# A change to a kernel

A Trainium2 kernel in raw Bass. Each change is traced through the code before it is run; then its result is given, and at the end why.

## The inputs

From the reference program:

~~~python
D_MODEL = 1024
BATCH = 1
SEQ = 256
DEPTH = 4
CHUNK = 64
N_MIXERS = 3
HEAD_DIM = 64
N_HEADS = D_MODEL // HEAD_DIM
FOX_BLOCK = 128
B_LEFT_CHUNKS = 8
REL_CLIP = 128
C_KV_HEADS = N_HEADS // 8
C_GROUP = N_HEADS // C_KV_HEADS
C_WINDOW = 128
C_LEFT_CHUNKS = C_WINDOW // CHUNK - 1
ROPE_THETA = 10000.0
D_FF = 2816
CONV_WIDTH = 3
PLE_DIM = 256
EPS = 1e-6
FORGET_BIAS = 4.0
N_A = (DEPTH + 2) // 3
N_B = (DEPTH + 1) // 3
N_C = DEPTH // 3
kernel_name = "hybrid_streaming_fox_relpos_swa_convffn"
_drawn_inputs = setup_inputs
def setup_inputs(seed: int = 0) -> dict:
    key = jax.random.key(seed)
    ks = jax.random.split(key, 24)
    f32 = jnp.float32
    D = D_MODEL
    nrm = lambda k, shape, s: jax.random.normal(k, shape, f32) * s
    gain = lambda k, shape: 1.0 + 0.05 * jax.random.normal(k, shape, f32)
    c_cols = D + 2 * C_KV_HEADS * HEAD_DIM
    return {
        "x": nrm(ks[0], (BATCH, SEQ, D), 1.0),
        "p": nrm(ks[1], (DEPTH, BATCH, SEQ, PLE_DIM), 1.0),
        "attn_norm": gain(ks[2], (DEPTH, D)),
        "w_in_a": nrm(ks[3], (N_A, D, 3 * D + N_HEADS), D ** -0.5),
        "b_f": FORGET_BIAS + 0.5 * jax.random.normal(ks[4], (N_A, N_HEADS), f32),
        "qn_a": gain(ks[5], (N_A, HEAD_DIM)),
        "kn_a": gain(ks[6], (N_A, HEAD_DIM)),
        "w_in_b": nrm(ks[7], (N_B, D, 3 * D), D ** -0.5),
        "rel_bias": nrm(ks[8], (N_B, 2 * REL_CLIP + 1, N_HEADS), 0.5),
        "qn_b": gain(ks[9], (N_B, HEAD_DIM)),
        "kn_b": gain(ks[10], (N_B, HEAD_DIM)),
        "w_in_c": nrm(ks[11], (N_C, D, c_cols), D ** -0.5),
        "sinks": nrm(ks[12], (N_C, N_HEADS), 0.5),
        "qn_c": gain(ks[13], (N_C, HEAD_DIM)),
        "kn_c": gain(ks[14], (N_C, HEAD_DIM)),
        "w_o": nrm(ks[15], (DEPTH, D, D), D ** -0.5),
        "ffn_norm": gain(ks[16], (DEPTH, D)),
        "w_up": nrm(ks[17], (DEPTH, D, 2 * D_FF), D ** -0.5),
        "conv_w": nrm(ks[18], (DEPTH, CONV_WIDTH, 2 * D_FF), CONV_WIDTH ** -0.5),
        "conv_b": nrm(ks[19], (DEPTH, 2 * D_FF), 0.01),
        "w_down": nrm(ks[20], (DEPTH, D_FF, D), D_FF ** -0.5),
        "ple_norm": gain(ks[21], (DEPTH, D)),
        "w_ple_gate": nrm(ks[22], (DEPTH, D, D), D ** -0.5),
        "w_ple_proj": nrm(ks[23], (DEPTH, PLE_DIM, D), PLE_DIM ** -0.5),
    }
def setup_inputs(seed=0):
    import zlib
    import numpy as np
    out = dict(_drawn_inputs(seed))
    spreads = {}
    factors = {'qn_a': 3.612,
     'kn_a': 4.14,
     'qn_b': 8.0,
     'kn_b': 8.0,
     'sinks': 8.0,
     'qn_c': 8.0,
     'kn_c': 8.0,
     'conv_b': 4.768,
     'ple_norm': 3.917}
    for name, (base, spread) in spreads.items():
        noise = np.random.default_rng([zlib.crc32(name.encode()), seed]).standard_normal(out[name].shape)
        drawn = base * np.exp(spread * noise) if base else spread * noise
        out[name] = __import__('jax').numpy.asarray(drawn.astype(out[name].dtype))
    for name, factor in factors.items():
        out[name] = (out[name] * factor).astype(out[name].dtype)
    return out
~~~

## The kernel

This version passes the check below. Parts that the changes do not touch are left out, as marked.

~~~python
from contextlib import ExitStack
import concourse.bass as bass
from concourse import mybir
import numpy as np
F32 = mybir.dt.float32
F32R = mybir.dt.float32r
ALU = mybir.AluOpType
ACT = mybir.ActivationFunctionType
AX = mybir.AxisListType
P = 128
D = 1024
SEQ = 256
DEPTH = 4
TT = SEQ // P
KC = D // P
HEADS = 16
# ... lines 17 to 23 left out
FOX, REL, SWA = 0, 1, 2
MIXER = [i % 3 for i in range(DEPTH)]
# ... lines 26 to 35 left out
for _m in MIXER:
# ... lines 37 to 51 left out
FIRST_BLOCK = [sum(len(BLOCKS[m]) for m in MIXER[:i]) for i in range(DEPTH)]
ITEMS = {m: [s for s in SEQUENCE[m] if b[s[0]][0] != "v"] for m, b in BLOCKS.items()}
VS = {m: [s for s in SEQUENCE[m] if "v" in b[s[0]][0]] for m, b in BLOCKS.items()}
FIRST_ITEM = [sum(len(ITEMS[m]) for m in MIXER[:i]) for i in range(DEPTH)]
FIRST_V = [sum(len(VS[m]) for m in MIXER[:i]) for i in range(DEPTH)]
# ... lines 57 to 59 left out
PAIRS = HEADS // 2
# ... lines 61 to 66 left out
STEP_ITEMS = {FOX: {1: (6, 7)}, REL: {1: (6, 7)}, SWA: {2: (4,), 3: (5,)}}
RSTD_ORDER = {FOX: range(8), REL: range(8), SWA: (0, 2, 1, 3, 4, 5)}
STEP_O = {FOX: {6: ((0, 0),), 7: ((1, 0),), 8: ((0, 1), (1, 1))},
          SWA: {6: ((0, 0),), 8: ((1, 0), (0, 1)), 9: ((1, 1),), 10: ((2, 0),)}}
STEP_O[REL] = STEP_O[FOX]
O_TAIL = {FOX: ((2, 0), (2, 1), (3, 0), (3, 1)), SWA: ((2, 1), (3, 0), (3, 1))}
O_TAIL[REL] = O_TAIL[FOX]
BEFORE_STEP_V = {FOX: {2: (1,)}, REL: {2: (1,)}, SWA: {}}
# ... lines 75 to 81 stand in the diff
    return len(BLOCKS[m]) - 1
def item_heads(m, block):
    return 2 if BLOCKS[m][block][0] == "kv" else 8
def pieces(m):
    return [(i, g, t) for i in range(2, len(BLOCKS[m])) for g in range(BLOCKS[m][i][2]) for t in range(TT)]
class Chain:
    def __init__(self, engine, sem):
        self.engine, self.sem, self.n = engine, sem, 0
    def inc(self, ins):
        ins.then_inc(self.sem, 1)
        self.n += 1
    def wait(self):
        self.engine.wait_ge(self.sem, self.n)
def over_units(engine, first, count, body, peel=False):
# ... lines 96 to 109 left out
def trunk(nc, weights, x_in, p_in, gains, smalls, gainT_in, bf_in, conv, wf_in, rel_in, ident_in, consts_in, out):
    with ExitStack() as ctx:
        sb = lambda name, shape, dt=F32, c=ctx: c.enter_context(nc.sbuf_tensor(name, shape, dt))
# ... lines 113 to 131 left out
        p_hi = sb("p_hi", [P, 2, SEQ], F32R)
        p_lo = sb("p_lo", [P, 2, SEQ], F32R)
# ... lines 134 to 139 left out
        den = sb("den", [P, 2, HEADS])
        esink = sb("esink", [P, 2, HEADS])
        bf = sb("bf", [HEADS, 2])
        sel = sb("sel", [P, HEADS], F32R)
        cum = sb("cum", [P, SEQ], F32R)
        with ExitStack() as ffn:
            gT_hi = sb("gT_hi", [P, FC, SEQ], F32R, ffn)
            gT_lo = sb("gT_lo", [P, FC, SEQ], F32R, ffn)
            gate_c = sb("gate_c", [P, 2, SEQ], F32, ffn)
# ... lines 149 to 155 stand in the diff
        kT_lo = sb("kT_lo", [P, HEADS // 2, SEQ], F32R)
        v_hi = sb("v_hi", [P, TT, D], F32R)
        v_lo = sb("v_lo", [P, TT, D], F32R)
        pT_hi = sb("pT_hi", [P, 2, 2, 3 * P], F32R)
        pT_lo = sb("pT_lo", [P, 2, 2, 3 * P], F32R)
        qn = sb("qn", [P, 3, 512])
        with ExitStack() as only_fox:
            fz = sb("fz", [HEADS, SEQ], F32, only_fox)
            fe = sb("fe", [HEADS, SEQ], F32, only_fox)
            fmin = sb("fmin", [HEADS, SEQ], F32, only_fox)
        with ExitStack() as only_swa:
            rope_c = sb("rope_c", [P, 512], F32, only_swa)
            rope_s = sb("rope_s", [P, 2, 512], F32, only_swa)
            qr = sb("qr", [P, TT, HEADS], F32, only_swa)
# ... lines 170 to 175 stand in the diff
        sc_tok = tok_row[:, 512:512 + 4 * 3 * P].rearrange("p (b n) -> p b n", b=4)
        sc_gain = gain[:, 0:2 * 3 * P].rearrange("p (b n) -> p b n", b=2)
        def sc(m, h):
            slot = h % SC[m]
            return sc_tok[:, slot, :] if slot < 4 else sc_gain[:, slot - 4, :]
        bank = [ctx.enter_context(nc.psum_tensor(f"bank{i}", [P, 512], F32)) for i in range(8)]
        acc, aux = bank[:4], bank[4:]
# ... lines 183 to 196 left out
        def rstd_count(L, i):
            return FIRST_ITEM[L] + RSTD_ORDER[MIXER[L]].index(i) + 1
# ... lines 199 to 218 left out
        p_landed = sem("p_landed")
# ... lines 220 to 258 left out
        p_ready = sem("p_ready")
        rden_ready = sem("rden_ready")
# ... lines 261 to 270 left out
        esink_ready = sem("esink_ready")
# ... lines 272 to 279 left out
        ps_hi = sem("ps_hi")
        ps_ready = sem("ps_ready")
# ... lines 282 to 294 left out
        def wait_block(engine, L, i, t):
            if t == 0:
                engine.wait_ge(in_done, FIRST_BLOCK[L] + i + 1)
            else:
                engine.wait_ge(unit_used, FIRST_IN[L] + sum(b[2] for b in BLOCKS[MIXER[L]][:i + 1]))
# ... lines 300 to 308 left out
        def item_gain(L, i):
            which = 0 if BLOCKS[MIXER[L]][ITEMS[MIXER[L]][i][0]][0] == "q" else 1
# ... lines 311 to 313 left out
        def _(sp):
# ... lines 315 to 329 left out
            for t in range(TT):
                for b in range(2):
                    c = slice(b * 512, (b + 1) * 512)
# ... lines 333 to 337 left out
        def _(act):
            own = Chain(act, act_own)
            def split_hi(u, slot, half, first=False, halves=(0, 1)):
                for q in halves:
# ... lines 342 to 345 left out
                    nc.scalar.activation(w_hi[:, slot, q * HALF:(q + 1) * HALF], w_raw[:, raw, :], ACT.Copy).then_inc(hi_ready, 1)
            def split_next(u):
                if u + RING < UNITS:
                    split_hi(u + RING, u % RING, half_of(u + RING))
            def split_half(first, j):
                u = first + j // 2 + RING
                split_hi(u, u % RING, half_of(u), halves=(j % 2,))
            def split_looped(u, slot, half, k):
                split_hi(u + RING, slot, lambda q: (half(q)[0], half(q)[1] + 2 * RING // RAW))
            def square(n, t):
                for b in range(2):
                    c = slice(b * 512, (b + 1) * 512)
# ... lines 358 to 364 left out
            def round_hT(n, t):
                for b in range(2):
                    act.wait_ge(tr_done, 4 * n + 2 * t + b + 1)
                    nc.scalar.activation(hT_hi[:, 4 * b:4 * b + 4, t * P:(t + 1) * P],
                                         row_bank(n, t, b)[:, :].rearrange("p (c s) -> p c s", c=4),
                                         ACT.Copy).then_inc(hT_hi_ready, 1)
# ... lines 371 to 375 left out
            def norm(n, units, before=None, between=None):
                units = list(units)
                if before:
                    before(0)
                    split_half(units[0], 0)
                    square(n, 0)
                    split_half(units[0], 1)
# ... lines 383 to 406 left out
            round_hT(0, 1)
            split_hi(3, 3, half_of(3), first=True)
            act.wait_ge(small_landed, 80)
            nc.scalar.activation(wf_hi[:], wf_raw[:], ACT.Copy).then_inc(wf_hi_ready, 1)
            nc.scalar.activation(nsink[:], sink, ACT.Copy, scale=-1.0).then_inc(sink_ready, 1)
            act.wait_ge(consts_landed, 16)
            nc.scalar.activation(sel[:], sel_raw, ACT.Copy).then_inc(sel_ready, 1)
# ... lines 414 to 421 stand in the diff
                        act.wait_ge(qk_tr, n + 1)
                        hi, _, c, k = item_place(m, i)
                        t = ITEMS[m][i][1]
                        nc.scalar.activation(hi[:, c:c + k, t * P:(t + 1) * P],
                                             item_bank(m, i)[:, 0:k * P].rearrange("p (c s) -> p c s", c=k),
                                             ACT.Copy, scale=1.0 if m == SWA else item_gain(L, i)).then_inc(qkT_hi_ready, 1)
                def evacuate_item(i):
# ... lines 429 to 434 left out
                    nc.scalar.activation(qn[:, n % 3, 0:cols], src[:, 0:cols], ACT.Copy).then_inc(raw_ready, 1)
# ... lines 436 to 438 left out
                    if BLOCKS[m][blk][0] == "kv":
                        for twice in range(2):
                            ins = nc.scalar.activation(
                                v_hi[:, t, 0:256].rearrange("p (h c d) -> p h c d", c=2, d=HD)[:, :, twice, :],
                                src[:, P:2 * P].rearrange("p (h d) -> p h d", d=HD), ACT.Copy)
                        ins.then_inc(v_hi_ready, 1)
                def evacuate_v(j):
# ... lines 446 to 448 left out
                    nc.scalar.activation(v_hi[:, t, c * 512:(c + 1) * 512], in_bank(blk, t)[:, :], ACT.Copy).then_inc(v_hi_ready, 1)
                def gate_logs():
                    act.wait_ge(f_z, L // 3 + 1)
                    own.inc(nc.scalar.activation(fe[:], fz[:], ACT.Abs))
                    own.wait()
                    own.inc(nc.scalar.activation(fe[:], fe[:], ACT.Exp, scale=-1.0))
                    own.wait()
                    nc.scalar.activation(fe[:], fe[:], ACT.Ln, bias=1.0).then_inc(f_ln, 1)
                def round_cum():
                    act.wait_ge(cum_sum, L // 3 + 1)
                    act.wait_ge(cum_zero, 1)
                    nc.scalar.activation(cum[HD:HD + HEADS, :], fz[:], ACT.Copy)
                    nc.scalar.activation(cum[0:HEADS, :], fz[:], ACT.Copy).then_inc(cum_hi_ready, 1)
                if L == 0:
                    act.wait_ge(gainT_ready, 3)
                first = FIRST_IN[L]
                evacuate_item(0)
# ... lines 466 to 478 stand in the diff
                    evacuate_item(3)
                    split_next(first + 3)
                    copy_items(0)
                    if m == FOX:
                        gate_logs()
                    copy_items(1)
                    if m == FOX:
                        round_cum()
                    split_next(first + 4)
                    copy_items(2)
# ... lines 489 to 491 left out
                    copy_items(3)
                    split_next(first + 6)
                    evacuate_item(6)
                    copy_items(4)
                    evacuate_item(7)
                    split_next(first + 7)
                    copy_items(5)
                def exps(h):
                    g = HEADS * L + h
                    for qb in range(2):
# ... lines 502 to 506 left out
                        nc.scalar.activation(sc(m, h)[:, c0:c1], sc(m, h)[:, c0:c1], ACT.Exp,
                                             bias=nmax[:, qb, h:h + 1], scale=qr[:, qb, h:h + 1] if m == SWA else -1.0,
                                             accum_out=den[:, qb, h:h + 1]).then_inc(p_ready, 1)
                def sink_exps(pair):
                    act.wait_ge(esum_ready, pair + 1)
                    hs = slice(2 * pair, 2 * pair + 2)
                    nc.scalar.activation(esink[:, :, hs], esink[:, :, hs], ACT.Exp).then_inc(esink_ready, 1)
                def round_pT(h):
# ... lines 515 to 517 left out
                    if PAIRS * L + pair >= 2:
                        act.wait_ge(pv_done, PAIRS * L + pair - 1)
                    nc.scalar.activation(pT_hi[:, pair % 2, h % 2, :], pt_bank(h)[:, 0:3 * P], ACT.Copy).then_inc(pt_hi_ready, 1)
                def round_o(pair):
                    act.wait_ge(pv_done, PAIRS * L + pair + 1)
# ... lines 523 to 526 left out
                    for e in range(2):
                        r = slice(e * HD, (e + 1) * HD)
                        ins = nc.scalar.activation(hT_hi[r, pair, :], value_bank(pair)[r, e * SEQ:(e + 1) * SEQ], ACT.Copy)
                    ins.then_inc(o_hi_ready, 1)
                for s in range(PAIRS + LAG[m] + 2):
                    for j in BEFORE_STEP_V[m].get(s, ()):
                        evacuate_v(j)
                    if m == SWA:
# ... lines 535 to 540 stand in the diff
                            sink_exps(s)
                    if s < PAIRS:
                        exps(2 * s)
                        exps(2 * s + 1)
                    if m != SWA and s >= LAG[m] + 2:
                        round_o(s - LAG[m] - 2)
                    if m == SWA and s == 0:
                        evacuate_item(5)
                    for j in STEP_V[m].get(s, ()):
                        evacuate_v(j)
# ... lines 551 to 559 stand in the diff
                split_next(FIRST_O[L] + 1)
                split_next(FIRST_O[L] + 2)
                square(n1, 0)
                square(n1, 1)
                act.wait_ge(ple_first, L + 1)
                for b in range(2):
                    nc.scalar.activation(pp[:, 0, b * 512:(b + 1) * 512], ple_banks[b][:, :], ACT.Copy).then_inc(pp_first, 1)
                round_hT(n1, 0)
                split_half(FIRST_O[L] + 3, 0)
                round_hT(n1, 1)
                split_half(FIRST_O[L] + 3, 1)
                split_next(FIRST_PLE[L])
                def up_unit(u, slot, half, k):
# ... lines 573 to 585 left out
                    nc.scalar.activation(gT_hi[:, k, :], gate_c[:, b, :], ACT.Copy).then_inc(gT_hi_ready, 1)
# ... lines 587 to 597 left out
        def _(dve):
            own = Chain(dve, dve_own)
            def split_lo(u, slot, half, halves=(0, 1)):
                for q in halves:
                    dve.wait_ge(hi_ready, u * 2 + (q + 1))
                    cols = slice(q * HALF, (q + 1) * HALF)
                    nc.vector.tensor_tensor(w_lo[:, slot, cols], w_raw[:, half(q)[0], :], w_hi[:, slot, cols].bitcast(F32),
                                            ALU.subtract).then_inc(lo_ready, 1)
            def split_next(u):
                if u + RING < UNITS:
                    split_lo(u + RING, u % RING, half_of(u + RING))
            def split_half(first, j):
                u = first + j // 2 + RING
                split_lo(u, u % RING, half_of(u), halves=(j % 2,))
            def split_looped(u, slot, half, k):
                split_lo(u + RING, slot, half)
            def add_tile(n, t):
                for b in range(2):
                    c = slice(b * 512, (b + 1) * 512)
                    wait_tile(dve, n - 1, t, b)
                    nc.vector.tensor_tensor(x[:, t, c], x[:, t, c], row_bank(n, t, b)[:, :], ALU.add).then_inc(x_ready, 1)
            def add_gated(L, t):
                for b in range(2):
                    c = slice(b * 512, (b + 1) * 512)
# ... lines 622 to 625 left out
                    own.inc(nc.vector.tensor_tensor(tok[:, t, c], tok[:, t, c], pp[:, t, c], ALU.mult))
                    own.wait()
                    nc.vector.tensor_tensor(x[:, t, c], x[:, t, c], tok[:, t, c], ALU.add).then_inc(x_ready, 1)
            def normalise(n, t):
# ... lines 630 to 634 left out
                for b in range(2):
                    c = slice(b * 512, (b + 1) * 512)
                    nc.vector.scalar_tensor_tensor(tok[:, t, c], x[:, t, c], rstd[:, t:t + 1], gain[:, c],
                                                   ALU.mult, ALU.mult).then_inc(tok_ready, 1)
            def rest_hT(n, t):
                for b in range(2):
                    dve.wait_ge(hT_hi_ready, 4 * n + 2 * t + b + 1)
                    part = (slice(None), slice(4 * b, 4 * b + 4), slice(t * P, (t + 1) * P))
                    nc.vector.tensor_tensor(hT_lo[part], row_bank(n, t, b)[:, :].rearrange("p (c s) -> p c s", c=4),
                                            hT_hi[part].bitcast(F32), ALU.subtract).then_inc(hT_ready, 1)
            def norm(n, units, add, between=None):
                units = list(units)
                add(0)
                if n % 3 == 0:
                    split_half(units[0], 0)
                    normalise(n, 0)
                    split_half(units[0], 1)
                    split_half(units[1], 0)
                    rest_hT(n, 0)
                    split_half(units[1], 1)
                    add(1)
                    split_next(units[-2])
                else:
# ... lines 658 to 662 left out
                    add(1)
# ... lines 664 to 677 left out
            normalise(0, 1)
            split_lo(1, 1, half_of(1))
            split_lo(2, 2, half_of(2))
            rest_hT(0, 1)
            split_lo(3, 3, half_of(3))
            dve.wait_ge(wf_hi_ready, 1)
            nc.vector.tensor_tensor(wf_lo[:], wf_raw[:], wf_hi[:].bitcast(F32), ALU.subtract).then_inc(wf_ready, 1)
# ... lines 685 to 692 stand in the diff
                    if i >= 4:
                        dve.wait_ge(hrstd_ready, rstd_count(L, i - 4))
                    elif item0:
                        dve.wait_ge(hrstd_ready, item0)
                    nc.vector.reduce_sum(hsum[:, n % 4, 0:cols // HD],
                                         sq[:, 0:cols].rearrange("p (h d) -> p h d", d=HD),
                                         axis=AX.X).then_inc(hsum_ready, 1)
                def turn_item(i):
                    n, cols = item0 + i, item_cols(m, i)
                    blk, t = ITEMS[m][i]
                    heads = cols // HD
                    which = 0 if BLOCKS[m][blk][0] == "q" else 1
                    dve.wait_ge(raw_ready, n + 1)
                    if which:
                        item = qn[:, n % 3, 0:cols].rearrange("p (h d) -> p h d", d=HD)
                        dve.wait_ge(hrstd_ready, rstd_count(L, i))
                        nc.vector.tensor_tensor(item, item, hrstd[:, n % 2, 0:heads].unsqueeze(2).to_broadcast([P, heads, HD]),
                                                ALU.mult).then_inc(qn_scaled, 1)
                        dve.wait_ge(qn_scaled, i // 2 + 1)
                    if i >= 2:
                        dve.wait_ge(qn_ready, n - 1)
                    halves = lambda a: a.rearrange("p (h a d) -> p h a d", a=2, d=HD // 2)
                    src, dst, table = halves(qn[:, n % 3, 0:cols]), halves(rope_s[:, i % 2, 0:cols]), rtab[:, which, 1, t, :]
                    for a in range(2):
                        ins = nc.vector.tensor_tensor(dst[:, :, a, :], src[:, :, 1 - a, :],
                                                      table[:, (1 - a) * HD // 2:(2 - a) * HD // 2].unsqueeze(1)
                                                      .to_broadcast([P, heads, HD // 2]), ALU.mult)
                    ins.then_inc(rope_s_ready, 1)
                def rest_items(*items):
                    for i in items:
                        n = item0 + i
                        dve.wait_ge(qkT_hi_ready, n + 1)
                        hi, lo, c, k = item_place(m, i)
                        t = ITEMS[m][i][1]
                        part = (slice(None), slice(c, c + k), slice(t * P, (t + 1) * P))
                        src = item_bank(m, i)[:, 0:k * P].rearrange("p (c s) -> p c s", c=k)
                        if m == SWA:
                            ins = nc.vector.tensor_tensor(lo[part], src, hi[part].bitcast(F32), ALU.subtract)
                        else:
                            ins = nc.vector.scalar_tensor_tensor(lo[part], src, item_gain(L, i), hi[part].bitcast(F32),
                                                                 ALU.mult, ALU.subtract)
                        ins.then_inc(qkT_ready, 1)
                def rest_v(j):
# ... lines 736 to 739 left out
                    if kind == "v":
                        cols = slice(c * 512, (c + 1) * 512)
                        ins = nc.vector.tensor_tensor(v_lo[:, t, cols], src[:, :], v_hi[:, t, cols].bitcast(F32), ALU.subtract)
                    else:
                        for twice in range(2):
                            at = lambda a: a[:, t, 0:256].rearrange("p (h c d) -> p h c d", c=2, d=HD)[:, :, twice, :]
                            ins = nc.vector.tensor_tensor(at(v_lo), src[:, P:2 * P].rearrange("p (h d) -> p h d", d=HD),
                                                          at(v_hi).bitcast(F32), ALU.subtract)
                    ins.then_inc(v_ready, 1)
                def gate_in():
                    k = L // 3
                    dve.wait_ge(f_done, k + 1)
                    nc.vector.tensor_scalar(fz[:], aux[1][0:HEADS, 0:SEQ], bf[:, k:k + 1], None, ALU.add).then_inc(f_z, 1)
                def gate_sum():
                    k = L // 3
                    own.inc(nc.vector.tensor_scalar(fmin[:], fz[:], 0.0, None, ALU.min))
                    own.wait()
                    dve.wait_ge(f_ln, k + 1)
                    nc.vector.tensor_tensor_scan(fz[:], fmin[:], fe[:], 0.0, ALU.add, ALU.subtract).then_inc(cum_sum, 1)
                def rest_cum():
                    dve.wait_ge(cum_hi_ready, L // 3 + 1)
                    for r in (HD + CUM_LO, CUM_LO):
                        ins = nc.vector.tensor_tensor(cum[r:r + HEADS, :], fz[:], cum[0:HEADS, :].bitcast(F32), ALU.subtract)
                    ins.then_inc(cum_ready, 1)
                first = FIRST_IN[L]
# ... lines 765 to 784 stand in the diff
                    split_next(first)
                    sum_item(2)
                    split_next(first + 1)
                    split_next(first + 2)
                    sum_item(3)
                    split_next(first + 3)
                    rest_items(0)
                    if m == FOX:
                        gate_in()
                    rest_items(1)
# ... lines 795 to 799 left out
                    rest_items(2)
                    sum_item(4)
                    sum_item(5)
                    split_next(first + 5)
                    rest_items(3)
                    split_next(first + 6)
                    sum_item(6)
                    rest_items(4)
                    sum_item(7)
                    split_next(first + 7)
                    rest_items(5)
                def mask_scores(h):
# ... lines 812 to 817 left out
                    for qb in range(2):
                        c0, c1 = (0, P) if qb == 0 else (P, 3 * P)
                        table = rel[:, (h // 2) % 2, h % 2, :] if m == REL else maskF if m == FOX else maskW
                        nc.vector.tensor_tensor_reduce(out=sc(m, h)[:, c0:c1], in0=aux[h % 2][:, qb * SEQ:qb * SEQ + c1 - c0],
                                                       in1=table[:, P * (1 - qb):SEQ], scale=-1.0 if m == REL else 1.0,
                                                       scalar=-3.0e38 if m == SWA else 3.0e38, op0=ALU.add,
                                                       op1=ALU.max if m == SWA else ALU.min,
                                                       accum_out=nmax[:, qb, h:h + 1]).then_inc(s_min, 1)
                def sink_sums(pair):
                    hs = slice(2 * pair, 2 * pair + 2)
                    dve.wait_ge(s_min, 2 * (HEADS * L + 2 * pair + 2))
                    dve.wait_ge(hrstd_ready, item0 + (4 if pair < 4 else 6))
                    own.inc(nc.vector.tensor_tensor(nmax[:, :, hs], nmax[:, :, hs], qr[:, :, hs], ALU.mult))
                    own.wait()
                    nc.vector.scalar_tensor_tensor(nmax[:, :, hs], nmax[:, :, hs], -1.0,
                                                   nsink[:, hs].unsqueeze(1).to_broadcast([P, 2, 2]),
                                                   ALU.mult, ALU.min).then_inc(max_ready, 1)
                    dve.wait_ge(max_ready, pair + 1)
                    nc.vector.tensor_tensor(esink[:, :, hs], nmax[:, :, hs], sink[:, hs].unsqueeze(1).to_broadcast([P, 2, 2]),
# ... lines 837 to 847 stand in the diff
                    nc.vector.tensor_tensor(pT_lo[:, pair % 2, h % 2, :], pt_bank(h)[:, 0:3 * P],
                                            pT_hi[:, pair % 2, h % 2, :].bitcast(F32), ALU.subtract).then_inc(pt_ready, 1)
                def rest_o(pair):
                    dve.wait_ge(o_hi_ready, PAIRS * L + pair + 1)
                    for e in range(2):
                        r = slice(e * HD, (e + 1) * HD)
                        ins = nc.vector.tensor_tensor(hT_lo[r, pair, :], value_bank(pair)[r, e * SEQ:(e + 1) * SEQ],
                                                      hT_hi[r, pair, :].bitcast(F32), ALU.subtract)
# ... lines 856 to 858 left out
                for s in range(PAIRS + LAG[m] + 2):
                    for j in BEFORE_STEP_V[m].get(s, ()):
                        rest_v(j)
                    if s < PAIRS:
                        mask_scores(2 * s)
                        mask_scores(2 * s + 1)
                        if m == SWA:
                            sink_sums(s)
                    if m == SWA:
# ... lines 868 to 879 stand in the diff
                        for j in STEP_SPLITS[m].get(s - 1, ()):
                            split_half(first, j)
                    else:
                        if s >= LAG[m] + 2:
                            rest_o(s - LAG[m] - 2)
                        for j in STEP_V[m].get(s, ()):
                            rest_v(j)
# ... lines 887 to 897 stand in the diff
                split_half(FIRST_O[L] + 2, 0)
                add_tile(n1, 0)
                split_half(FIRST_O[L] + 2, 1)
                add_tile(n1, 1)
                normalise(n1, 0)
                normalise(n1, 1)
                rest_hT(n1, 0)
                split_half(FIRST_O[L] + 3, 0)
                rest_hT(n1, 1)
                split_half(FIRST_O[L] + 3, 1)
# ... lines 908 to 911 left out
                def up_unit(u, slot, half, k):
# ... lines 913 to 915 left out
                    for tap in (1, 0):
                        lag = 2 - tap
                        for side, buf in ((0, gate_c), (1, up_c)):
                            if tap == 0:
                                dve.wait_ge(conv_tap, k * 2 + (2 * FC * L + side + 1))
                            ins = nc.vector.scalar_tensor_tensor(
                                buf[:, b, lag:SEQ], up_bank(L, slot)[:, side * SEQ:side * SEQ + SEQ - lag],
                                c[:, 4 * side + tap:4 * side + tap + 1], buf[:, b, lag:SEQ], ALU.mult, ALU.add)
# ... lines 924 to 936 left out
        def _(pool):
            own = Chain(pool, pool_own)
# ... lines 939 to 943 left out
            def rsqrt(dst, src, width, done):
                own.inc(nc.gpsimd.tensor_scalar(src, src, EPS, None, ALU.add))
                own.wait()
                nc.gpsimd.tensor_tensor(dst, src, neghalf[:, 0:width], ALU.pow).then_inc(done, 1)
            def norm_rstd(n):
                for t in range(TT):
                    pool.wait_ge(ssq_ready, 2 * n + t + 1)
                    own.inc(nc.gpsimd.tensor_tensor(ssq[:, t, 0:1], ssq[:, t, 0:1], ssq[:, t, 1:2], ALU.add))
                    own.wait()
                    rsqrt(rstd[:, t:t + 1], ssq[:, t, 0:1], 1, rstd_ready)
            own.inc(nc.gpsimd.memset(neghalf[:], -0.5))
            own.wait()
# ... lines 956 to 962 stand in the diff
            pool.dma_start(conv_sb[:], conv).then_inc(small_landed, 16)
            nc.gpsimd.memset(cum[:].bitcast(F32), 0.0).then_inc(cum_zero, 1)
            pool.wait_ge(small_landed, 80)
            for L in range(DEPTH):
                if MIXER[L] != SWA:
                    nc.gpsimd.tensor_scalar(gainT[:, L, 0:1], gainT[:, L, 0:1], HD ** -0.5 if MIXER[L] == REL else -(HD ** -0.5),
                                            None, ALU.mult).then_inc(gainT_ready, 1)
            own.inc(nc.gpsimd.tensor_scalar(hgain[:, :, 0, :], hgain[:, :, 0, :], HD ** -0.5, None, ALU.mult))
            own.wait()
            for L in range(DEPTH):
                m = MIXER[L]
# ... lines 974 to 980 stand in the diff
                    load_gain(3 * L + 1)
                if m == REL:
                    load_bias(0)
                    load_bias(1)
                if m == SWA:
                    for which in range(2):
                        for table, a in ((cos.unsqueeze(2).to_broadcast([P, TT, 2, HD // 2]), 0), (sin, 1)):
                            own.inc(nc.gpsimd.tensor_tensor(
# ... lines 989 to 992 left out
                    own.wait()
                def item_rstd(i):
                    n, heads = item0 + i, item_heads(m, ITEMS[m][i][0])
                    blk, t = ITEMS[m][i]
                    kind, c, _ = BLOCKS[m][blk]
                    pool.wait_ge(hsum_ready, n + 1)
                    into = qr[:, t, 8 * c:8 * c + 8] if m == SWA and kind == "q" else hrstd[:, n % 2, 0:heads]
                    rsqrt(into, hsum[:, n % 4, 0:heads], heads, hrstd_ready)
# ... lines 1001 to 1007 left out
                def turn_item(i):
                    n, heads = item0 + i, item_heads(m, ITEMS[m][i][0])
                    blk, t = ITEMS[m][i]
                    which = 0 if BLOCKS[m][blk][0] == "q" else 1
                    cols = heads * HD
                    pool.wait_ge(raw_ready, n + 1)
                    if which:
                        pool.wait_ge(qn_scaled, i // 2 + 1)
                    own.inc(nc.gpsimd.tensor_tensor(rope_c[:, 0:cols].rearrange("p (h d) -> p h d", d=HD),
                                                    qn[:, n % 3, 0:cols].rearrange("p (h d) -> p h d", d=HD),
                                                    rtab[:, which, 0, t, :].unsqueeze(1).to_broadcast([P, heads, HD]), ALU.mult))
                    own.wait()
                    pool.wait_ge(rope_s_ready, i + 1)
                    copies = item_place(m, i)[3] * P // cols
                    part = lambda a: a.rearrange("p (h d) -> p h d", d=HD).unsqueeze(2).to_broadcast([P, heads, copies, HD])
                    nc.gpsimd.tensor_tensor(qn[:, n % 3, 0:copies * cols].rearrange("p (h c d) -> p h c d", c=copies, d=HD),
                                            part(rope_c[:, 0:cols]), part(rope_s[:, i % 2, 0:cols]), ALU.add).then_inc(qn_ready, 1)
                    pool.wait_ge(qn_ready, n + 1)
                def prepare_bias(pair):
                    pool.wait_ge(rel_landed[pair % 2], 16 * (pair // 2 + 1))
                    r = rel[:, pair % 2, :, SEQ - CHUNK:SEQ]
                    nc.gpsimd.tensor_tensor(r, r, maskB.unsqueeze(1).to_broadcast([P, 2, CHUNK]), ALU.add).then_inc(bias_ready, 1)
                def normalise_p(h):
                    pool.wait_ge(rden_ready, HEADS * L + h + 1)
                    for c, qb in ((slice(0, P), 0), (slice(P, 3 * P), 1)):
                        nc.gpsimd.tensor_scalar(sc(m, h)[:, c], sc(m, h)[:, c], den[:, qb, h:h + 1], 1.0,
                                                ALU.mult, ALU.mult).then_inc(pn_ready, 1)
                if m == SWA:
                    item_rstd(0)
                    turn_item(0)
                    turn_item(1)
                    item_rstd(2)
                    turn_item(2)
                    turn_item(3)
                    item_rstd(1)
                    item_rstd(3)
                else:
                    for i in range(len(ITEMS[m])):
                        if i == 6 and m == REL:
                            prepare_bias(0)
                            prepare_bias(1)
                        item_rstd(i)
                        scale_item(i)
                for s in range(PAIRS):
                    if m == REL and s + 2 < PAIRS:
                        pool.wait_ge(s_min, 2 * (HEADS * L + 2 * s + 2))
# ... lines 1054 to 1065 stand in the diff
                norm_rstd(3 * L + 1)
                load_gain(3 * L + 2)
                def up_unit(u, slot, half, k):
                    b = slot % 2
                    pool.wait_ge(silu_done, k + (FC * L + 1))
                    nc.gpsimd.tensor_tensor(gate_c[:, b, :], gate_c[:, b, :], up_c[:, b, :], ALU.mult).then_inc(prod_done, 1)
                    pool.wait_ge(gT_hi_ready, k + (FC * L + 1))
                    nc.gpsimd.tensor_tensor(gT_lo[:, k, :], gate_c[:, b, :], gT_hi[:, k, :].bitcast(F32), ALU.subtract).then_inc(gT_ready, 1)
# ... lines 1074 to 1078 left out
        def _(pe):
# ... lines 1080 to 1091 left out
            def rows_unit(first, k, count, t, left_hi, left_lo, banks, chunks=(0, 1)):
                slot = (first + k) % RING
                ts = slice(t * P, (t + 1) * P)
# ... lines 1095 to 1105 left out
            def last_rows_unit(first, k, count, t, left_hi, left_lo, banks):
                slot = (first + k) % RING
                ts = slice(t * P, (t + 1) * P)
# ... lines 1109 to 1128 left out
            for L in range(DEPTH):
                m = MIXER[L]
                item0 = FIRST_ITEM[L]
                n0 = 3 * L
                def in_unit(i, g, u, t):
# ... lines 1134 to 1136 left out
                    ts = slice(t * P, (t + 1) * P)
                    for c in range(chunks):
                        k = chunks * g + c
                        col = slice(c * width, (c + 1) * width)
# ... lines 1141 to 1204 left out
                for j in range(EARLY_PIECES[m]):
                    piece(j)
                    transpose_items(*ITEMS_AFTER_PIECE[m].get(j, ()))
# ... lines 1208 to 1210 left out
                def score_pair(pair):
# ... lines 1212 to 1219 left out
                    halves = [slice(0, HD), slice(HD, P)]
                    for qb in range(2):
                        keys = P if qb == 0 else SEQ
                        cols = slice(qb * SEQ, qb * SEQ + keys)
                        ts = slice(qb * P, (qb + 1) * P)
# ... lines 1225 to 1249 left out
                def values(pair):
# ... lines 1251 to 1255 left out
                    else:
                        pe.wait_ge(o_ready, PAIRS * L + pair - 1)
                    vc = (pair // 4 if m == SWA else pair) * P
                    both = value_bank(pair)[:, :].rearrange("p (e s) -> p e s", e=2)
                    for kc, ps, dst in ((0, slice(0, SEQ), both), (1, slice(SEQ, 3 * P), both[:, :, P:SEQ])):
# ... lines 1261 to 1263 left out
                def o_piece(k, t):
# ... lines 1265 to 1272 left out
                    pe.wait_ge(o_ready, PAIRS * L + 2 * k + 2)
# ... lines 1274 to 1279 left out
                for s in range(PAIRS + LAG[m] + 1):
                    if s < PAIRS:
                        score_pair(s)
                    if m != SWA:
                        for j in STEP_PIECES[m].get(s, ()):
                            piece(j)
                        for k, t in STEP_O[m].get(s, ()):
                            o_piece(k, t)
                    if LAG[m] <= s < PAIRS + LAG[m]:
                        transpose_p(2 * (s - LAG[m]))
                        transpose_p(2 * (s - LAG[m]) + 1)
                    transpose_items(*STEP_ITEMS[m].get(s, ()))
                    if s > LAG[m]:
                        values(s - LAG[m] - 1)
                    if m == SWA:
                        for j in STEP_PIECES[m].get(s, ()):
                            piece(j)
                        for k, t in STEP_O[m].get(s, ()):
# ... lines 1298 to 1301 left out
                pe.wait_ge(ps_ready, L + 1)
                rows_unit(FIRST_PLE[L], 0, 1, 0, p_hi, p_lo, ple_banks).then_inc(ple_first, 1)
                transpose_tok(n0 + 1, 0)
                rows_unit(FIRST_PLE[L], 0, 1, 1, p_hi, p_lo, ple_banks, chunks=(0,))
                transpose_tok(n0 + 1, 1)
                rows_unit(FIRST_PLE[L], 0, 1, 1, p_hi, p_lo, ple_banks, chunks=(1,)).then_inc(unit_used, 1)
                pe.wait_ge(pp_first, 2 * (L + 1))
                def up_unit(u, slot, half, k):
# ... lines 1310 to 1312 left out
                    for side in range(2):
                        for c in range(KC):
                            if side == 0 and c in (0, KC // 2):
                                pe.wait_ge(hT_ready, 4 * (n0 + 1) + (3 if c == 0 else 4))
                            col = slice(c * 256 + side * P, c * 256 + (side + 1) * P)
# ... lines 1318 to 1379 left out
def kernel(**inputs):
# ... lines 1381 to 1384 left out
    for L, m in enumerate(MIXER):
# ... lines 1386 to 1390 left out
    heads = [np.stack([a[f"qn_{'abc'[m]}"][L // 3], a[f"kn_{'abc'[m]}"][L // 3]]) for L, m in enumerate(MIXER)]
# ... lines 1392 to 1394 left out
    arrays = {
        "weights": np.stack(units).reshape(UNITS, P, 2, HALF).transpose(0, 2, 1, 3).reshape(2 * UNITS, P, HALF),
        "x_in": a["x"][0],
        "p_in": a["p"][:, 0].reshape(DEPTH, SEQ, 2, P).transpose(0, 3, 2, 1),
# ... lines 1399 to 1415 left out
~~~

## The check

Each version is built for the chip and then run in the instruction-level simulator with its race detector on. The run must end, and the outputs must be finite and agree with the reference within bounds. A version can fail by a data race, a semaphore race, a deadlock, NaN or inf, wrong values, a read of memory that it has not written, or a refusal by the build. The simulator fills memory that was never written with NaN and refuses most reads of bytes that still belong to an earlier tile.

## Change 1, to the kernel above

~~~diff
--- before.py
+++ after.py
@@ -75,7 +75,7 @@
 STEP_V = {FOX: {1: (0,), 4: (2,), 5: (3,)}, SWA: {}}
 STEP_V[REL] = STEP_V[FOX]
 STEP_SPLITS = {FOX: {1: (16,), 2: (17, 18), 3: (19,), 4: (20,), 5: (21,), 6: (22,), 7: (23,)},
-               SWA: {1: (8,), 2: (9,)}}
+               SWA: {3: (4,), 4: (5,), 5: (6,), 6: (7,), 7: (8,), 8: (9,)}}
 STEP_SPLITS[REL] = STEP_SPLITS[FOX]
 LAST_UNIT = [u for L in range(DEPTH) for u in (FIRST_PLE[L] - 1, FIRST_GATE[L] - 1, FIRST_GATE[L] + ROW_UNITS - 1)]
 def last_block(m):
@@ -149,7 +149,8 @@
             up_c = sb("up_c", [P, 2, SEQ], F32, ffn)
             pp = sb("pp", [P, TT, D], F32, ffn)
         with ExitStack() as early:
-            p_raw = sb("p_raw", [P, 2, SEQ], F32, early)
+            sb("unused", [P, 20 * SEQ], F32, early)
+            p_late = sb("p_late", [P, 2, SEQ], F32, early)
         qT_hi = sb("qT_hi", [P, HEADS // 2, SEQ], F32R)
         qT_lo = sb("qT_lo", [P, HEADS // 2, SEQ], F32R)
         kT_hi = sb("kT_hi", [P, HEADS // 2, SEQ], F32R)
@@ -170,6 +171,9 @@
             rtab = sb("rtab", [P, 2, 2, TT, HD], F32, only_swa)
         with ExitStack() as only_rel:
             rel = sb("rel", [P, 2, 2, SEQ], F32, only_rel)
+            p_end = sb("p_end", [P, 2, SEQ], F32, only_rel)
+        def p_raw(L):
+            return p_late[:] if MIXER[L] == SWA else p_end[:]
         tok_row = tok[:].rearrange("p t d -> p (t d)")
         SC = {FOX: 4, REL: 4, SWA: 6}
         sq = tok_row[:, 0:512]
@@ -414,8 +418,6 @@
             for L in range(DEPTH):
                 m = MIXER[L]
                 item0, v0 = FIRST_ITEM[L], FIRST_V[L]
-                act.wait_ge(p_landed, 16 * (L + 1))
-                nc.scalar.activation(p_hi[:], p_raw[:], ACT.Copy).then_inc(ps_hi, 1)
                 def copy_items(*items):
                     for i in items:
                         n = item0 + i
@@ -466,13 +468,15 @@
                 evacuate_item(1)
                 split_next(first)
                 evacuate_item(2)
-                split_next(first + 1)
                 if m == SWA:
                     evacuate_item(3)
-                    copy_items(0)
-                    split_next(first + 2)
-                    copy_items(1, 2, 3)
-                    split_next(first + 3)
+                    copy_items(0, 1)
+                    split_next(first + 1)
+                    copy_items(2)
+                else:
+                    split_next(first + 1)
+                if m == SWA:
+                    copy_items(3)
                     evacuate_item(4)
                 else:
                     split_next(first + 2)
@@ -535,6 +539,7 @@
                         if LAG[m] <= s < PAIRS + LAG[m]:
                             round_pT(2 * (s - LAG[m]))
                             round_pT(2 * (s - LAG[m]) + 1)
+                        copy_items(*STEP_ITEMS[m].get(s, ()))
                         if s >= LAG[m] + 2:
                             round_o(s - LAG[m] - 2)
                         if s < PAIRS:
@@ -551,9 +556,13 @@
                     if m != SWA and LAG[m] <= s < PAIRS + LAG[m]:
                         round_pT(2 * (s - LAG[m]))
                         round_pT(2 * (s - LAG[m]) + 1)
-                    copy_items(*STEP_ITEMS[m].get(s, ()))
+                    if m != SWA:
+                        copy_items(*STEP_ITEMS[m].get(s, ()))
                     for j in STEP_SPLITS[m].get(s, ()):
                         split_half(first, j)
+                    if s == PAIRS:
+                        act.wait_ge(p_landed, 16 * (L + 1))
+                        nc.scalar.activation(p_hi[:], p_raw(L), ACT.Copy).then_inc(ps_hi, 1)
                     if s == PAIRS + 1:
                         split_next(FIRST_O[L])
                 n1 = 3 * L + 1
@@ -685,8 +694,6 @@
             for L in range(DEPTH):
                 m = MIXER[L]
                 item0, v0 = FIRST_ITEM[L], FIRST_V[L]
-                dve.wait_ge(ps_hi, L + 1)
-                nc.vector.tensor_tensor(p_lo[:], p_raw[:], p_hi[:].bitcast(F32), ALU.subtract).then_inc(ps_ready, 1)
                 def sum_item(i):
                     n, cols = item0 + i, item_cols(m, i)
                     dve.wait_ge(sq_ready, n + 1)
@@ -765,20 +772,19 @@
                 if m == SWA:
                     sum_item(0)
                     rest_v(0)
+                    sum_item(1)
                     turn_item(0)
-                    sum_item(1)
                     turn_item(1)
-                    split_next(first)
+                    split_half(first, 0)
                     sum_item(2)
                     rest_v(1)
+                    split_half(first, 1)
                     turn_item(2)
-                    split_next(first + 1)
                     sum_item(3)
                     turn_item(3)
-                    rest_items(0)
-                    split_next(first + 2)
-                    rest_items(1, 2, 3)
-                    split_next(first + 3)
+                    rest_items(0, 1)
+                    split_next(first + 1)
+                    rest_items(2, 3)
                 else:
                     sum_item(0)
                     sum_item(1)
@@ -837,11 +843,14 @@
                                             ALU.add).then_inc(esum_ready, 1)
                 def invert_sums(h):
                     dve.wait_ge(p_ready, 2 * (HEADS * L + h + 1))
-                    if m == SWA:
-                        dve.wait_ge(esink_ready, h // 2 + 1)
-                        own.inc(nc.vector.tensor_tensor(den[:, :, h:h + 1], den[:, :, h:h + 1], esink[:, :, h:h + 1], ALU.add))
-                        own.wait()
                     nc.vector.reciprocal(den[:, :, h:h + 1], den[:, :, h:h + 1]).then_inc(rden_ready, 1)
+                def invert_with_sinks(pair):
+                    hs = slice(2 * pair, 2 * pair + 2)
+                    dve.wait_ge(p_ready, 2 * (HEADS * L + 2 * pair + 2))
+                    dve.wait_ge(esink_ready, pair + 1)
+                    own.inc(nc.vector.tensor_tensor(den[:, :, hs], den[:, :, hs], esink[:, :, hs], ALU.add))
+                    own.wait()
+                    nc.vector.reciprocal(den[:, :, hs], den[:, :, hs]).then_inc(rden_ready, 2)
                 def rest_pT(h):
                     pair = h // 2
                     dve.wait_ge(pt_hi_ready, HEADS * L + h + 1)
@@ -868,12 +877,15 @@
                         if LAG[m] <= s < PAIRS + LAG[m]:
                             rest_pT(2 * (s - LAG[m]))
                             rest_pT(2 * (s - LAG[m]) + 1)
+                        rest_items(*STEP_ITEMS[m].get(s, ()))
+                        if 1 <= s <= PAIRS:
+                            invert_with_sinks(s - 1)
                         if s >= LAG[m] + 2:
                             rest_o(s - LAG[m] - 2)
                     else:
                         for j in STEP_SPLITS[m].get(s - 1, ()):
                             split_half(first, j)
-                    if s < PAIRS:
+                    if m != SWA and s < PAIRS:
                         invert_sums(2 * s)
                         invert_sums(2 * s + 1)
                     if m == SWA:
@@ -887,11 +899,14 @@
                         if LAG[m] <= s < PAIRS + LAG[m]:
                             rest_pT(2 * (s - LAG[m]))
                             rest_pT(2 * (s - LAG[m]) + 1)
-                    rest_items(*STEP_ITEMS[m].get(s, ()))
+                    if m != SWA:
+                        rest_items(*STEP_ITEMS[m].get(s, ()))
                     if m == SWA and s < 2:
                         sum_item(4 + s)
                         turn_item(4 + s)
                     if s == PAIRS + 1:
+                        dve.wait_ge(ps_hi, L + 1)
+                        nc.vector.tensor_tensor(p_lo[:], p_raw(L), p_hi[:].bitcast(F32), ALU.subtract).then_inc(ps_ready, 1)
                         split_next(FIRST_O[L])
                 n1 = 3 * L + 1
                 split_next(FIRST_O[L] + 1)
@@ -956,7 +971,7 @@
             pool.dma_start(small[:], bass.AP(smalls.tensor, 0, [[0, P], [1, S_END]])).then_inc(small_landed, 16)
             pool.dma_start(gainT[:], gainT_in).then_inc(small_landed, 16)
             norm_rstd(0)
-            pool.dma_start(p_raw[:], p_in[0]).then_inc(p_landed, 16)
+            pool.dma_start(p_raw(0), p_in[0]).then_inc(p_landed, 16)
             pool.dma_start(wf_raw[:], wf_in).then_inc(small_landed, 16)
             pool.dma_start(bf[:], bf_in).then_inc(small_landed, 16)
             pool.dma_start(consts[:], consts_in).then_inc(consts_landed, 16)
@@ -974,7 +989,7 @@
                 item0 = FIRST_ITEM[L]
                 if L:
                     pool.wait_ge(unit_used, FIRST_GATE[L - 1])
-                    pool.dma_start(p_raw[:], p_in[L]).then_inc(p_landed, 16)
+                    pool.dma_start(p_raw(L), p_in[L]).then_inc(p_landed, 16)
                     norm_rstd(3 * L)
                     pool.wait_ge(x_ready, 12 * L)
                 if m != SWA:
@@ -1054,12 +1069,12 @@
                         load_bias(s + 2)
                     if m == REL and s and s + 1 < PAIRS:
                         prepare_bias(s + 1)
+                    if m == SWA and s < 2:
+                        turn_item(4 + s)
                     normalise_p(2 * s)
                     normalise_p(2 * s + 1)
                     if m == SWA and s < 2:
-                        turn_item(4 + s)
-                    if m == SWA and 1 <= s < 3:
-                        item_rstd(3 + s)
+                        item_rstd(4 + s)
                 if m == SWA:
                     pool.wait_ge(pt_done, HEADS * L + 12)
                     load_gain(3 * L + 1)
~~~

### Trace

1. Hunks in order.
   - `STEP_SPLITS[SWA]`: two half splits at steps 1 and 2 become six (j = 4..9) at steps 3..8.
   - Allocation: `p_raw` becomes `unused` plus `p_late` in `early`, and `p_end` behind `rel`. `p_raw(L)` selects one.
   - ACT: the `p_hi` copy moves from layer start to `s == PAIRS`. SWA prologue splits and copies are reordered; SWA `copy_items` moves earlier within a step.
   - DVE: the `p_lo` subtract moves to `s == PAIRS + 1`. SWA prologue is reordered. SWA uses `invert_with_sinks(s - 1)`, adding 2 to `rden_ready`. `rest_items` moves earlier.
   - Pool: DMAs target `p_raw(L)`; `turn_item(4 + s)` precedes `normalise_p`; `item_rstd(4 + s)` runs at s = 0, 1.

2. Are all SWA splits still made once, in order? `split_half` uses `u = first + j // 2 + RING`, half `j % 2`. Units count 1 (kv) + 2 + 2, because j stopped at 9 and `FIRST_O` follows. The prologue covers first and first+1; j = 4,5 cover first+2, j = 6,7 first+3, j = 8,9 first+4. ACT performs j = 9 at s = 8 and `split_next(FIRST_O[L])` at s = 9. DVE uses `get(s - 1)`, so j = 9 comes at s = 9, ahead of the `split_next(FIRST_O[L])` that ends that step. The `hi_ready` and `lo_ready` order is kept.

3. Do the weights arrive in time? With the ring of four (slots 0..3 filled at the start, though the RING line is left out), source first+2 produces unit FIRST_O+1. DVE finishes it at s = 5; `o_piece(1, 0)` is at PE step 8. FIRST_O+2 is finished at s = 7 and used at 10; FIRST_O+3 at s = 9 and used in the tail. FIRST_O+0 comes from the prologue and is used at 6. No cycle appears. The second input unit of the last q block comes from `split_next(first)` on ACT and from `split_half(first, 0)` and `split_half(first, 1)` on DVE, still early on both engines.

4. DVE prologue, SWA. Items are kv t0, q0 t0, kv t1, q0 t1, q1 t0, q1 t1, consistent with `qn_scaled >= i // 2 + 1` for i = 0, 2.
   DVE runs sum 0, v 0, sum 1, turn 0, turn 1, half 0, sum 2, v 1, half 1, turn 2, sum 3, turn 3, rest 0,1, split, rest 2,3. ACT runs evacuate 0, 1, split(first), evacuate 2, 3, copy 0,1, split(first+1), copy 2, 3, evacuate 4.
   Half 0 needs ACT's split(first), which follows evacuate 1 and needs no later DVE work. Rest 0,1 needs copy 0,1, after evacuate 3, whose `sq` needs sum 2, already issued. Could sum 1 ahead of turn 0 block? It needs evacuate 1, hence q0 t0 on PE. `pieces(m)` starts at block 2, so blocks 0 and 1 precede piece-driven transposes; the printed lines show no transpose of item 0 inside them, though lines 1141 to 1204 are left out. No cycle is visible.

5. `p_late` bytes. In the region freed by `ffn`, `unused` takes 20·256·4 = 20480 bytes and `p_late` takes 20480..22528. Later tensors there: `qT_hi` 0..8192, `qT_lo` to 16384, `kT_hi` to 24576. So `p_late` is `kT_hi` chunks 4 and 5, and `gT_hi` chunks 20 and 21. Only SWA (L = 2) uses it. Does SWA write those K chunks? The kv item has 2 heads and duplicates them: its 256 columns are 2 chunks, and V correspondingly uses `pair // 4` and columns 0:256. `item_place` is left out, but two K chunks at the low end leave 4 and 5 free.
   The L = 2 DMA waits `unit_used >= FIRST_GATE[1]`, after every down-projection read of `gT_hi`. Its readers, ACT at s = 8 and DVE at s = 9, precede `ps_ready`, which PE awaits before the FFN rewrites `gT_hi`. Closed.

6. `p_end` bytes. From the base of the mixer-only region, `rel` is 2·2·256·4 = 4096 bytes and `p_end` is 4096..6144. FOX tensors end at 3072. SWA has `rope_c` to 2048, `rope_s` to 6144, `qr` to 6272, `rtab` to 8320. The peak does not grow. The base is 32768 + 16384 + 12288 + 6144 = 67584 past the ffn start, while ffn ends at 57344, so no FFN buffer overlaps.
   `p_end` equals `rope_s` slot 1. L = 1 reads `p_end` before `ps_ready`, PE's PLE unit and the whole FFN; slot 1 is written in L = 2. For L = 3 the DMA comes after Pool's last `rope_s` read, closed by `pool.wait_ge(qn_ready, n + 1)`, and DVE's writes by `rope_s_ready`. For L = 0 to L = 1, `unit_used` covers the `p_hi`/`p_lo` chain. Clean.

7. Are `p_hi` and `p_lo` ready? ACT's and DVE's loops reach s = PAIRS + 1 because their range is PAIRS + LAG + 2. ACT waits `p_landed` at 16·(L+1), one DMA in flight per layer. DVE waits `ps_hi` at L+1, then PE waits `ps_ready` L+1 after its loop. The previous layer's PE read ended before the next p DMA began. Each engine's `p_raw(L)` operand is SBUF F32 of shape [P, 2, SEQ].

8. Inversion one step late. Does anything in DVE step s need pair s-1 before `invert_with_sinks(s - 1)`? `rest_pT` handles pair s-LAG. LAG is left out, but `STEP_O[SWA]` has key 10 and PE's range is PAIRS+LAG+1, so LAG is at least 2. Then `rest_pT` at step s needs pair s-2 or older, inverted by step s-1. A LAG of 1 would have hung; it is excluded.
   Slot reuse: six score slots mean `mask_scores` for pair s needs pair s-3 transposed. That pair was inverted at step s-2, so this closes for LAG 2 or 3. At s = 8 pair 7 is inverted; the last trip is present.

9. Counts in the inversion. The `p_ready` wait is 2·(16L + 2·pair + 2), both blocks of both heads. `esink_ready >= pair + 1` suits the single SWA layer. The add is followed by `own.wait()` before the reciprocal, as the Trainium skill's VectorE page requires for a same-engine read after write. `rden_ready` rises by 2 per pair, so at the end of the layer it is 16·(L+1), which layer 3 expects. Pool's waits h+1 and h+2 are both met at the pair's increment.
   Is an increment of 2 legal? The Trainium skill's overview says compute semaphores increment by 1. No printed compute instruction in the passing kernel uses another value, and no printed check refuses 2. This remains a risk, not a shown failure; the arithmetic is right if it is accepted.

10. Pool in SWA steps. Step 0: `turn_item(4)` needs `rope_s_ready` 5, from the end of DVE step 0, which needs only masks, sink sums and ACT's evacuate 4 from the prologue. Then normalise 0,1 needs DVE step 1. Step 1: `turn_item(5)` needs the end of DVE step 1. There `invert_with_sinks(0)` needs only ACT exps of step 0, and `sum_item(5)` needs evacuate 5 of ACT step 0, whose square needs sum 4 at the end of DVE step 0. No cycle.
   `item_rstd(4)` and `(5)` keep RSTD order 4, 5 and precede `sink_sums(4)`, which waits item0+6; they need inversions of pairs 0 and 1, at DVE steps 1 and 2.

11. Earlier copies. ACT step 2 copies item 4 before its own exps. PE step 2 reaches `transpose_items(4)` after `score_pair(2)` and perhaps transposing pair 0, which needs exps of step 0 and the inversion of DVE step 1. It needs nothing from ACT step 2's exps. DVE `rest_items(4)` precedes `invert_with_sinks(1)`, needed only at PE step 3 or later. Item 5 at step 3 follows the same pattern, and heads 8 to 15 are scored from step 4. The bank choice in `item_bank` is left out, but PE's order is unchanged.

12. Weighing. The riskiest new access is the L = 2 DMA into `p_late` over `gT_hi` and `kT_hi`; it closes with `pool.wait_ge(unit_used, FIRST_GATE[L - 1])` and the two-chunk K of SWA. The late inversion closes through LAG ≥ 2. What remains is the increment of 2 and the unseen PE lines. The forecast is a pass.

Verdict before the run: it passes the check (chance of passing: 82 in 100).

### Result

The version passed the check. It also gave the right result on a Trainium2 chip.

## Why change 1 passed

A near version read memory that it had not written, or went out of bounds:

~~~text
RuntimeError: Attempt to read data for sbuf tensor p_raw (id: 59) accessed memory that's potentially conflicting with
  - fz (line 112, 
~~~

From that version to this one:

~~~diff
--- before.py
+++ after.py
@@ -149,4 +149,7 @@
             up_c = sb("up_c", [P, 2, SEQ], F32, ffn)
             pp = sb("pp", [P, TT, D], F32, ffn)
+        with ExitStack() as early:
+            sb("unused", [P, 20 * SEQ], F32, early)
+            p_late = sb("p_late", [P, 2, SEQ], F32, early)
         qT_hi = sb("qT_hi", [P, HEADS // 2, SEQ], F32R)
         qT_lo = sb("qT_lo", [P, HEADS // 2, SEQ], F32R)
@@ -169,5 +172,7 @@
         with ExitStack() as only_rel:
             rel = sb("rel", [P, 2, 2, SEQ], F32, only_rel)
-        p_raw = sb("p_raw", [P, 2, SEQ])
+            p_end = sb("p_end", [P, 2, SEQ], F32, only_rel)
+        def p_raw(L):
+            return p_late[:] if MIXER[L] == SWA else p_end[:]
         tok_row = tok[:].rearrange("p t d -> p (t d)")
         SC = {FOX: 4, REL: 4, SWA: 6}
@@ -558,5 +563,5 @@
                     if s == PAIRS:
                         act.wait_ge(p_landed, 16 * (L + 1))
-                        nc.scalar.activation(p_hi[:], p_raw[:], ACT.Copy).then_inc(ps_hi, 1)
+                        nc.scalar.activation(p_hi[:], p_raw(L), ACT.Copy).then_inc(ps_hi, 1)
                     if s == PAIRS + 1:
                         split_next(FIRST_O[L])
@@ -902,5 +907,5 @@
                     if s == PAIRS + 1:
                         dve.wait_ge(ps_hi, L + 1)
-                        nc.vector.tensor_tensor(p_lo[:], p_raw[:], p_hi[:].bitcast(F32), ALU.subtract).then_inc(ps_ready, 1)
+                        nc.vector.tensor_tensor(p_lo[:], p_raw(L), p_hi[:].bitcast(F32), ALU.subtract).then_inc(ps_ready, 1)
                         split_next(FIRST_O[L])
                 n1 = 3 * L + 1
@@ -967,5 +972,5 @@
             pool.dma_start(gainT[:], gainT_in).then_inc(small_landed, 16)
             norm_rstd(0)
-            pool.dma_start(p_raw[:], p_in[0]).then_inc(p_landed, 16)
+            pool.dma_start(p_raw(0), p_in[0]).then_inc(p_landed, 16)
             pool.dma_start(wf_raw[:], wf_in).then_inc(small_landed, 16)
             pool.dma_start(bf[:], bf_in).then_inc(small_landed, 16)
@@ -985,5 +990,5 @@
                 if L:
                     pool.wait_ge(unit_used, FIRST_GATE[L - 1])
-                    pool.dma_start(p_raw[:], p_in[L]).then_inc(p_landed, 16)
+                    pool.dma_start(p_raw(L), p_in[L]).then_inc(p_landed, 16)
                     norm_rstd(3 * L)
                     pool.wait_ge(x_ready, 12 * L)
~~~

The most fragile point is the late read of `p`. ACT now reads it at `s == PAIRS` and DVE at `s == PAIRS + 1`, so its bytes must survive the whole mixer.

The near version put `p_raw = sb("p_raw", [P, 2, SEQ])` after the three `only_*` scopes had closed. From the allocation order, it took bytes 0..2048 of that region. `fz` and `fe` lie on the same bytes, and so do `rope_c` and the low half of `rel`. The message names a read of `p_raw` conflicting with `fz`. Likely this is the `p_hi` copy, after `gate_in` wrote `fz`; the message does not name the instruction.

The passing version places `p_end` after `rel`, at 4096..6144. The FOX tensors end at 3072 and `rel` at 4096, so FOX and REL leave it alone. In SWA those bytes are slot 1 of `rope_s`, so `return p_late[:] if MIXER[L] == SWA else p_end[:]` switches to `p_late`. `p_late` covers chunks 4 and 5 of `kT_hi`, which a two-head K item likely leaves free (`item_place` is not printed), and chunks 20 and 21 of `gT_hi`. Before the L = 2 load, `pool.wait_ge(unit_used, FIRST_GATE[L - 1])` orders out the old FFN readers. PE's `ps_ready` wait precedes the next FFN writes.

The deciding rule, that the simulator refuses most reads of bytes another tensor has since taken, comes from the check's text and the message.

The trace in hindsight. Steps 5 and 6 decided it: they placed `p_late` and `p_end` in bytes and compared them with every tensor sharing the region. Recounted, 20480..22528, 4096..6144, 3072, 8320, 67584 and 57344 all hold. Step 5 rested on the unprinted `item_place`, step 4 on the unprinted PE transposes, step 8 on LAG, bounded only from the `STEP_O[SWA]` key 10, and step 11 on `item_bank`. The result settles the doubt of step 9: `then_inc(rden_ready, 2)` was accepted by the build and the simulator, and the chip run gave the right result, although the Trainium skill's overview says compute semaphores increment by 1.

To carry over. When a read of a buffer is moved to the end of a phase, work out the buffer's bytes and compare them with every scoped tensor that the phase writes on the same addresses, separately for each layer type.
